# A change to a kernel

A Trainium2 kernel in raw Bass. Each change is traced through the code before it is run; then its result is given, and at the end why.

## The inputs

From the reference program:

~~~python
D_MODEL = 1024
BATCH = 1
SEQ = 256
DEPTH = 2
ATTN_HEADS = 8
HEAD_DIM = 64
ATTN_WIDTH = ATTN_HEADS * HEAD_DIM
CONV_GROUPS = 8
CONV_WIDTH = D_MODEL - ATTN_WIDTH
CONV_KERNEL = 31
MIX_IN = 3 * ATTN_WIDTH + 2 * CONV_WIDTH
ROPE_THETA = 10000.0
MOBA_BLOCK = 256
MOBA_TOPK = 3
MOBA_Q_CHUNK = 32
PEER_HEADS = 8
PEER_NKEYS = 128
PEER_EXPERTS = PEER_NKEYS * PEER_NKEYS
PEER_QDIM = 256
PEER_HALF = PEER_QDIM // 2
PEER_TOPK = 16
PEER_TOK_CHUNK = 128
DEEPNORM_ALPHA = (2 * DEPTH) ** 0.25
DEEPNORM_BETA = (8 * DEPTH) ** -0.25
LN_EPS = 1e-5
kernel_name = "hymba_moba_conformer_peer_deepnorm"
_drawn_inputs = setup_inputs
def setup_inputs(seed: int = 0) -> dict:
    key = jax.random.key(seed)
    ks = jax.random.split(key, 16)
    f32 = jnp.float32
    x = jax.random.normal(ks[0], (BATCH, SEQ, D_MODEL), f32)
    col_scale = jnp.concatenate([
        jnp.ones((2 * ATTN_WIDTH,), f32),
        jnp.full((ATTN_WIDTH,), DEEPNORM_BETA, f32),
        jnp.ones((2 * CONV_WIDTH,), f32)])
    w_in = jax.random.normal(ks[1], (DEPTH, D_MODEL, MIX_IN), f32) * D_MODEL ** -0.5 * col_scale
    conv_w = jax.random.normal(ks[2], (DEPTH, CONV_KERNEL, CONV_WIDTH), f32) * CONV_KERNEL ** -0.5
    conv_b = 0.01 * jax.random.normal(ks[3], (DEPTH, CONV_WIDTH), f32)
    conv_ln_g = 1.0 + 0.01 * jax.random.normal(ks[4], (DEPTH, CONV_WIDTH), f32)
    conv_ln_b = 0.01 * jax.random.normal(ks[5], (DEPTH, CONV_WIDTH), f32)
    w_out = jax.random.normal(ks[6], (DEPTH, D_MODEL, D_MODEL), f32) * D_MODEL ** -0.5 * DEEPNORM_BETA
    ln1_g = 1.0 + 0.01 * jax.random.normal(ks[7], (DEPTH, D_MODEL), f32)
    ln1_b = 0.01 * jax.random.normal(ks[8], (DEPTH, D_MODEL), f32)
    peer_wq = jax.random.normal(ks[9], (DEPTH, D_MODEL, PEER_HEADS * PEER_QDIM), f32) * D_MODEL ** -0.5
    peer_keys = jax.random.normal(ks[10], (DEPTH, PEER_HEADS, 2, PEER_NKEYS, PEER_HALF), f32) * PEER_HALF ** -0.5
    peer_u = jax.random.normal(ks[11], (DEPTH, PEER_EXPERTS, D_MODEL), f32) * D_MODEL ** -0.5
    peer_v = jax.random.normal(ks[12], (DEPTH, PEER_EXPERTS, D_MODEL), f32) * DEEPNORM_BETA
    ln2_g = 1.0 + 0.01 * jax.random.normal(ks[13], (DEPTH, D_MODEL), f32)
    ln2_b = 0.01 * jax.random.normal(ks[14], (DEPTH, D_MODEL), f32)
    return {"x": x, "w_in": w_in, "conv_w": conv_w, "conv_b": conv_b,
            "conv_ln_g": conv_ln_g, "conv_ln_b": conv_ln_b, "w_out": w_out,
            "ln1_g": ln1_g, "ln1_b": ln1_b, "peer_wq": peer_wq, "peer_keys": peer_keys,
            "peer_u": peer_u, "peer_v": peer_v, "ln2_g": ln2_g, "ln2_b": ln2_b}
def setup_inputs(seed=0):
    import zlib
    import numpy as np
    out = dict(_drawn_inputs(seed))
    spreads = {}
    factors = {'conv_b': 2.841, 'conv_ln_g': 3.419, 'conv_ln_b': 3.476}
    for name, (base, spread) in spreads.items():
        noise = np.random.default_rng([zlib.crc32(name.encode()), seed]).standard_normal(out[name].shape)
        drawn = base * np.exp(spread * noise) if base else spread * noise
        out[name] = __import__('jax').numpy.asarray(drawn.astype(out[name].dtype))
    for name, factor in factors.items():
        out[name] = (out[name] * factor).astype(out[name].dtype)
    return out
~~~

## The kernel

This version passes the check below. Parts that the changes do not touch are left out, as marked.

~~~python
from contextlib import ExitStack
import numpy as np
import concourse.bass as bass
from concourse import mybir
P = 128
SEQ, D, DEPTH = 256, 1024, 2
HEADS, DH = 8, 64
AW = HEADS * DH
CW = D - AW
TAPS = 31
PH, NK, TOPK = 8, 128, 16
HC = 2 * PH
ALPHA = (2 * DEPTH) ** 0.25
EPS = 1e-5
SCALE = DH ** -0.5
MASKED = -1e30
LOWEST = -3e38
TT = SEQ // P
KC = D // P
CT = CW // P
PAIRS = HEADS // 2
HALF = D // 2
AG0 = 0
QKV0 = AG0 + 2 * CT
WO0 = QKV0 + 3 * (KC // 2)
WQ0 = WO0 + KC
U0 = WQ0 + HC
V0 = U0 + NK
TILES = V0 + NK
RING = 4
HI_LEAD, LO_LEAD = 3, 2
WHI_LEAD, WLO_LEAD = 2, 1
GROUP = 8
GROUPS = SEQ // GROUP
GROUP_TILES = NK // 2 // GROUPS
TURN_GROUPS = RING // GROUP_TILES
SHIFTS, SHIFTED = 4, 3
STRIP = P // SHIFTS
WINDOW = 288
TAP_STEPS = (2, 8, 8)
assert SHIFTS * TAP_STEPS[-1] == TAPS + 1
PE_SHARE = SHIFTS * TAP_STEPS[0]
REACH = [SHIFTS * (steps - 1) + SEQ for steps in TAP_STEPS]
assert max(REACH) + SHIFTS - 1 <= WINDOW
PER_CHUNK = TAPS + 3
DVE_TAPS = ((0, 0, 4, 3, 4, 4, 4, 3), (4, 6, 4, 6, 2, 0, 6, 4))
assert sum(map(sum, DVE_TAPS)) == 2 * TAPS - PE_SHARE
PROBS_RING = 4
TURNS = NK // RING
LAST = TURNS - 1
TOP_GROUPS = 4
AT_START, AT_NORM = (20, 4), (0, 44)
KEEP_X = 5
SCORE_GROUPS = HC // TOP_GROUPS
PAIR_HEADS = 2
WIDE_TURN, EXP_TURN, CHOSEN_TURN = 7, 8, 14
ADD_LAG, GELU_LAG = RING, RING - 1
G_TURN = TURNS // 2
A_RESTS = ((1, 0, 1, 0),) * 6 + ((1, 1, 1, 0),) * 2
B_RESTS = (0, 1, 1, 0)
C_RESTS = (1, 1, 1)
PARTS = 3
SEG = NK // 2
WIDE, NARROW = 4, 4
WIDE_SUMS = WIDE * TOPK
SUMS = WIDE_SUMS + (TOPK - WIDE) * NARROW
assert (WIDE + 1) * (NARROW + 1) > TOPK
DVE_STEPS = 465
class Signal:
    def __init__(self, ctx, nc, name, per_layer, unit=1, primed=0):
        self.sem = ctx.enter_context(nc.semaphore(name))
        self.per_layer, self.unit, self.primed = per_layer, unit, primed
        self.one = (self.sem, unit)
    def __call__(self, layer, k):
        return self.sem, (layer * self.per_layer + k + self.primed) * self.unit
class Steps:
    def __init__(self, engine, sem, base, per_turn):
        self.engine, self.sem, self.per_turn = engine, sem, per_turn
        self.base, self.n = base, 0
    def __call__(self, instruction):
        instruction.then_inc(self.sem, 1)
        self.n += 1
        return self.n
    def settle(self, n=None):
        self.engine.wait_ge(self.sem, self.base + (self.n if n is None else n))
    def settle_alone(self, held):
        self.settle()
        self.engine.sem_inc(held, 1)
    def turn(self, i, per_turn):
        return Steps(self.engine, self.sem, self.base + self.n + i * per_turn, per_turn)
    def ended(self, turn, turns=1):
        assert turn.n == turn.per_turn, (turn.n, turn.per_turn)
        self.n += turns * turn.n
def build(nc, x_in, stream, keys_t, conv_p, ln_p, rope, causal, x1_dram, out):
    f32, f32r, u32, bf16 = (mybir.dt.float32, mybir.dt.float32r, mybir.dt.uint32,
                            mybir.dt.bfloat16)
    ALU, ACT = mybir.AluOpType, mybir.ActivationFunctionType
    X = mybir.AxisListType.X
    ds = bass.ds
    ctx = ExitStack()
    with ctx:
        start = (nc.sbuf_base + 31) // 32 * 32
        used = [start]
        def place(name, shape, dt=f32, at=None):
            size = int(np.prod(shape[1:])) * (2 if dt == bf16 else 4)
            if at is None:
                at = used[0]
                used[0] += size
            return nc.alloc_sbuf_tensor_at(name, shape, dt, offset=at)
        raw = place("raw", [P, RING, D])
        hi = place("hi", [P, RING, D], f32r)
        lo = place("lo", [P, RING, D], f32r)
        x_at = used[0]
        x = place("x", [P, TT, D])
        gated_a = place("gated_a", [P, PARTS, GROUP, SEG], bf16, at=x_at)
        one_hot = place("onehots", [P, GROUP, 3 * SEG], bf16, at=x_at + 3072)
        i_t = place("i_t", [P, SEQ, 3, 2], bf16, at=x_at + 6144)
        gate_rest = place("gate_rest", [P, PARTS - 1, P], at=x_at)
        used[0] = x_at + 6144 + SEQ * 3 * 2 * 2
        ident = place("ident", [P, P])
        iota = place("iota", [P, P])
        key_block = place("key_blocks", [P, 5, SEG], bf16)
        gate_part = place("gate_part", [P, GROUPS, PARTS, GROUP, 2], bf16)
        xt_at = used[0]
        xt = place("xt", [P, KC, 2, SEQ], f32r)
        ws = place("w_split", [P, RING, 2, SEQ], f32r, at=xt_at)
        ones = place("ones", [P, P])
        ident_b, tri = place("ident_b", [P, P], bf16), place("causal", [P, P], bf16)
        small = place("small", [P, 160])
        act = used[0]
        h = place("h", [P, NK * SEQ])
        assert used[0] <= nc.sbuf_top, used[0]
        h_blocks = h[:, :].rearrange("p (b t) -> p b t", t=SEQ)
        def inside(name, at, shape, dt=f32):
            assert at + int(np.prod(shape[1:])) * 4 <= NK * SEQ * 4
            return place(name, shape, dt, at=act + at)
        ln2_g, ln2_b = inside("ln2_g", 0, [P, D]), inside("ln2_b", 4096, [P, D])
        ln1_g, ln1_b = inside("ln1_g", 8192, [P, D]), inside("ln1_b", 12288, [P, D])
        rope_sb = inside("rope_sb", 16384, [P, TT, 2, DH])
        conv_sb = inside("conv_sb", 18944, [P, CT, TAPS + 3])
        u_pad = inside("u_pad", 19968, [P, CT, WINDOW])
        acc = inside("conv_acc", 24576, [P, CT, SEQ])
        xc = inside("conv_centred", 28672, [P, CT, SEQ])
        sq = inside("conv_squares", 32768, [P, CT, SEQ])
        sg = inside("sigmoid", 36864, [P, CT, SEQ])
        rstd = inside("conv_rstd", 40960, [P, 2, SEQ])
        q_sb = inside("q_rotated", 43008, [P, TT, AW])
        k_sb = inside("k_rotated", 47104, [P, TT, AW])
        m1, m2 = inside("rope_cos_part", 51200, [P, AW]), inside("rope_sin_part", 53248, [P, AW])
        v_sb = inside("v", 55296, [P, TT, AW])
        q_t = inside("q_t", 59392, [P, PAIRS, SEQ])
        k_t = inside("k_t", 63488, [P, PAIRS, SEQ])
        four_taps = inside("four_taps_of_strips", 68608, [P, SHIFTS, SHIFTED * PER_CHUNK - SHIFTS])
        tri_f = inside("causal_f", 67584, [P, P])
        pr = inside("probs", 73728, [P, PROBS_RING, 3 * P])
        p_t = inside("probs_t", 79872, [P, PROBS_RING, 3 * P])
        shifted = [inside(f"shifted_u{n}", at, [P, SHIFTS, WINDOW])
                   for n, at in enumerate((73728, 86016, 90624))]
        spread = [inside(f"spread_taps{n}", at, [P, SHIFTS, TAP_STEPS[n], STRIP])
                  for n, at in enumerate((79872, 95232, 99328))]
        mixed = inside("mixed", 104448, [P, KC, 2, SEQ], f32r)
        res = inside("residual", 120832, [P, TT, D])
        ln_spare = inside("ln_squares_unused", 86016, [P, D])
        qp_t = inside("peer_q_t", 19968, [P, HC, SEQ])
        keys_sb = inside("keys_sb", 67584, [P, HC, NK])
        s_at = (NK * 3 // 4) * SEQ * 4
        s_sb = inside("scores", s_at, [P, TT * HC * NK])
        t0 = s_at + TT * HC * NK * 4
        top_iu = inside("top_index_u", t0 + 2048, [P, TT, HC, TOPK], u32)
        sg_rest = inside("topk_rest", t0 + 4096, [P, TT, TOP_GROUPS, NK])
        top_v = inside("top_values", t0 + 9216, [P, TT, HC, TOPK])
        top_i = inside("top_index", t0 + 11264, [P, TT, HC, TOPK])
        best_v = inside("best_values", t0 + 13312, [P, TT, PH, TOPK])
        best_c = inside("best_places", t0 + 14336, [P, TT, PH, TOPK], u32)
        gate = inside("gates", t0 + 15360, [P, TT, PH, TOPK])
        comb = inside("pair_sums", t0, [P, PAIR_HEADS * TT, SUMS])
        comb_rest = inside("pair_sums_rest", t0 + 4096, [P, PAIR_HEADS * TT, SUMS])
        cmp = inside("place_matches", t0, [P, 2, TT, TOPK, TOPK])
        hit = inside("matched_keys", t0 + 4096, [P, 2, TT, TOPK, TOPK])
        def late(name, n, dt=f32):
            return inside(name, s_at + 1024 * n, [P, TT, PH, TOPK], dt)
        e1, e2, row_u, col_u = late("first_keys", 0), late("second_keys", 1), late("row_place", 2, u32), late("column_place", 3, u32)
        row_f, col_f, narrow_u, narrow_f = late("row_place_f", 4), late("column_place_f", 5), late("narrow_place", 6, u32), late("narrow_place_f", 7)
        is_narrow, place_f = late("is_narrow", 8), late("place_f", 9)
        gate_sum = inside("gate_sums", s_at + 10752, [P, TT, PH])
        gate_inv = inside("gate_inverses", s_at + 10816, [P, TT, PH])
        cut = [0]
        def piece(n):
            cut[0] += n
            assert cut[0] <= 160
            return small[:, cut[0] - n:cut[0]]
        row_max, neg_max, row_sum, row_inv = piece(16), piece(16), piece(16), piece(16)
        ln_sum, ln_mean, ln_squares = piece(2 * TT), piece(TT), piece(TT)
        ln_std, ln_rstd, eps = piece(TT), piece(TT), piece(1)
        strip_sum, strip_part = piece(STRIP), piece(STRIP)
        bank = [ctx.enter_context(nc.psum_tensor(f"bank{n}", [P, 512], f32)) for n in range(8)]
        acc_banks = bank[0:4]
        ring_banks = bank[4:8]
        ag_banks = [bank[2 * c:2 * c + 2] for c in range(CT)]
        conv_banks = {1: bank[5], 2: bank[7], 3: bank[6]}
        mean_bank, var_bank, pt_bank, pv_bank = bank[0], bank[1], bank[4], bank[5]
        score_banks = bank[6:8]
        def signal(name, per_layer, unit=1, primed=0):
            return Signal(ctx, nc, name, per_layer, unit, primed)
        raw_in = [signal(f"raw_in{j}", TILES // RING, 16) for j in range(RING)]
        hi_done = signal("hi_done", TILES)
        lo_done = [signal(f"lo_done{j}", TILES // RING) for j in range(RING)]
        tile_used = signal("tile_used", TILES, primed=RING)
        x_loaded = [signal(f"x_loaded{t}", 1, 16) for t in range(TT)]
        consts_made = signal("consts_made", 1)
        pool_setup = signal("pool_setup", 1)
        x_ready = signal("x_ready", 2 * TT, primed=2 * TT)
        xt_used = signal("first_chunks_used", 1)
        first_summed = signal("first_tokens_summed", 2)
        half_summed = signal("second_tokens_half_summed", 2)
        rope_in, ln1_in = signal("rope_in", 1, 16), signal("ln1_params_in", 2, 16)
        conv_in = signal("conv_params_in", 1, 16)
        keys_in = signal("keys_in", 1, 16)
        ln2_in = signal("ln2_params_in", 2, 16)
        xt_ps, xt_hi, xt_lo = signal("xt_ps", 8), signal("xt_hi", 8), signal("xt_lo", 8)
        sig_done, conv_u = signal("sigmoid_done", CT), signal("conv_u", CT)
        rotated, v_done = signal("rotated", 2 * TT), signal("v_done", TT)
        qk_ps, qk_done = signal("qk_t_ps", 4), signal("qk_t_done", 4)
        sc_ps = signal("scores_ps", HEADS)
        masks_made, eps_made = signal("masks_made", 2), signal("eps_made", 1)
        max_done, exp_done = signal("max_done", HEADS), signal("exp_done", 2 * HEADS)
        pr_done, pt_ps = signal("probs_done", HEADS), signal("probs_t_ps", HEADS)
        pt_done, pv_ps = signal("probs_t_done", HEADS), signal("pv_ps", PAIRS)
        mix_hi, mix_lo = signal("mixed_hi", PAIRS), signal("mixed_lo", PAIRS)
        mix_conv_hi, mix_conv = signal("mixed_conv_hi", CT), signal("mixed_conv", CT)
        acc_done, mean_ps = signal("conv_done", 1), signal("conv_mean_ps", 1)
        centred, sq_done = signal("conv_centred_done", 1), signal("conv_squares_done", 1)
        var_ps, var_done = signal("conv_var_ps", 1), signal("conv_var_done", 1)
        std_done, normed = signal("conv_std_done", 1), signal("conv_normed", CT)
        silu_done = signal("silu_done", CT)
        ln_meaned, ln_squared = signal("ln_mean", 2 * TT), signal("ln_squares", 2 * TT)
        ln_root = signal("ln_root", 2 * TT)
        x1_ready = signal("x1_ready", 2 * TT)
        x1_kept, x1_back = signal("x1_in_dram", TT, 16), signal("x1_back", TT, 16)
        u_kept = signal("u_in_dram", SHIFTED, 16)
        shifted_in = signal("shifted_u_in", SHIFTED * SHIFTS, 16)
        four_taps_in = signal("four_taps_in", SHIFTS, 16)
        strips_summed = signal("strip_sums", SHIFTS - 1)
        spread_made, conv_ps = signal("spread_taps_made", SHIFTED), signal("conv_ps", SHIFTED)
        conv_out = signal("conv_ps_out", 2)
        qp_done, sp_ps = signal("peer_q_done", HC), signal("peer_scores_ps", TT * 4)
        s_done = signal("peer_scores_done", TT * 4)
        best_done, gate_exp = signal("best_done", 1), signal("gate_exp", 1)
        chosen, chosen_ps = signal("chosen", 1), signal("chosen_t_ps", TT)
        tables = signal("chosen_tables", TT)
        n_wide = NK - RING * WIDE_TURN
        u_half, u_added = signal("u_half_kept", n_wide), signal("u_added", n_wide)
        gelu_done = signal("gelu_done", NK, primed=RING)
        hot_done, gated_done = signal("onehots_done", 2 * GROUPS), signal("gated_done", 2 * GROUPS)
        blocks_made = signal("key_blocks_made", 5)
        g_ps, w_done = signal("gate_matrix_ps", 2 * GROUPS), signal("w_done", 2 * GROUPS, primed=2)
        whi_done, wlo_done = signal("w_hi_done", NK), signal("w_lo_done", NK)
        out_done = signal("out_done", 1, 16)
        act_held = ctx.enter_context(nc.semaphore("act_held"))
        pe_held = ctx.enter_context(nc.semaphore("pe_held"))
        dve_held = ctx.enter_context(nc.semaphore("dve_held"))
        pool_held = ctx.enter_context(nc.semaphore("pool_held"))
        dve_steps = ctx.enter_context(nc.semaphore("dve_steps"))
        block = ctx.enter_context(nc.Block())
        @block.sync
        def _(sp):
            def load(turn, rows, j):
                sp.wait_ge(*lo_done[j](0, turn))
                sp.dma_start(raw[:, j, :], stream[ds((RING * rows + j) * P, P), :])\
                  .then_inc(*raw_in[j].one)
            sp.dma_start(raw[:, 0, :], stream[0:P, :]).then_inc(*raw_in[0].one)
            for t in range(TT):
                sp.dma_start(x[:, t, :], x_in[t * P:(t + 1) * P, :]).then_inc(*x_loaded[t].one)
            for j in range(1, RING):
                sp.dma_start(raw[:, j, :], stream[j * P:(j + 1) * P, :]).then_inc(*raw_in[j].one)
            turns = TILES // RING
# ... lines 277 to 307 left out
        def _(pool):
# ... lines 309 to 319 left out
            def diagonal(s):
                return ident[:, s * STRIP:(s + 1) * STRIP]
# ... lines 322 to 330 left out
            for layer in range(DEPTH):
                def w_rest(i, j):
                    pool.wait_ge(*whi_done(layer, RING * i + (j + 1)))
                    nc.gpsimd.tensor_tensor(
                        ws[:, j, 1, :], h[:, ds(i * (RING * SEQ) + j * SEQ, SEQ)],
                        ws[:, j, 0, :].bitcast(f32), ALU.subtract).then_inc(*wlo_done.one)
                with pool.Fori(0, TURNS) as i:
                    for j in range(RING):
                        w_rest(i, j)
        @block.scalar
        def _(act):
# ... lines 342 to 344 left out
            for layer in range(DEPTH):
                def head(turn, j):
                    turn, j = turn + j // RING, j % RING
                    act.wait_ge(*raw_in[j](layer, turn + 1))
                    act.wait_ge(*tile_used(layer, RING * turn + (j - RING + 1)))
                    nc.scalar.activation(hi[:, j, :], raw[:, j, :], ACT.Copy).then_inc(*hi_done.one)
                def x_heads(done):
                    for c in range(4):
                        act.wait_ge(*xt_ps(layer, done + c + 1))
                        nc.scalar.activation(
                            xt[:, 2 * c:2 * c + 2, 0, :],
                            ring_banks[c][:, :].rearrange("p (k t) -> p k t", k=2), ACT.Copy)\
                          .then_inc(*xt_hi.one)
                def root(which, t):
                    act.wait_ge(*ln_meaned(layer, TT * which + t + 1))
                    nc.scalar.activation(ln_spare[:, :], res[:, t, :], ACT.Square,
                                         bias=ln_mean[:, t:t + 1],
                                         accum_out=ln_squares[:, t:t + 1])\
                      .then_inc(*ln_squared.one)
                    act.wait_ge(*ln_squared(layer, TT * which + t + 1))
                    nc.scalar.activation(ln_std[:, t:t + 1], ln_squares[:, t:t + 1], ACT.Sqrt,
                                         scale=1.0 / D, bias=eps[:, :]).then_inc(*ln_root.one)
# ... lines 367 to 373 left out
                def qk_transposed(c):
                    act.wait_ge(*qk_ps(layer, c + 1))
                    nc.scalar.activation((q_t, k_t)[c // 2][:, 2 * (c % 2):2 * (c % 2) + 2, :],
                                         acc_banks[c][:, :]
                                         .rearrange("p (k t) -> p k t", k=2),
                                         ACT.Copy).then_inc(*qk_done.one)
                def kept_columns(n, s=0, width=WINDOW):
                    return x1_dram[0:P, n * WINDOW + s:n * WINDOW + s + width]
                def keep_u(n):
                    act.wait_ge(*conv_u(layer, CT - SHIFTED + n + 1))
                    act.dma_start(kept_columns(n), u_pad[:, CT - SHIFTED + n, :])\
                       .then_inc(*u_kept.one)
                def load_shifted(n):
                    act.wait_ge(*u_kept(layer, n + 1))
                    for s in range(SHIFTS):
                        act.dma_start(shifted[n][s * STRIP:(s + 1) * STRIP, :, 0:REACH[n]],
                                      kept_columns(n, s, REACH[n])
                                      .rearrange("(b c) t -> c b t", c=STRIP))\
                           .then_inc(*shifted_in.one)
# ... lines 393 to 406 left out
                def conv_from_ps(c):
                    act.wait_ge(*conv_ps(layer, c))
                    nc.scalar.activation(acc[:, c, :], conv_banks[c][:, 0:SEQ], ACT.Identity,
                                         scale=1.0, bias=conv_sb[:, c, TAPS:TAPS + 1])\
                      .then_inc(*conv_out.one)
# ... lines 412 to 429 left out
                def probs_transposed(g):
                    act.wait_ge(*pt_ps(layer, g + 1))
                    nc.scalar.activation(p_t[:, g % PROBS_RING, :], pt_bank[:, 0:3 * P], ACT.Copy)\
                      .then_inc(*pt_done.one)
                def pv_heads(pair):
                    act.wait_ge(*pv_ps(layer, pair + 1))
                    nc.scalar.activation(mixed[:, pair, 0, :], pv_bank[:, 0:SEQ], ACT.Copy)\
                      .then_inc(*mix_hi.one)
                def exps(g):
                    act.wait_ge(*max_done(layer, g + 1))
                    slot = g % PROBS_RING
                    for t, (c0, c1) in enumerate(((0, P), (P, 3 * P))):
                        nc.scalar.activation(pr[:, slot, c0:c1], score_banks[g % 2][:, c0:c1],
                                             ACT.Exp, scale=SCALE,
                                             bias=neg_max[:, 2 * g + t:2 * g + t + 1],
                                             accum_out=row_sum[:, 2 * g + t:2 * g + t + 1])\
                          .then_inc(*exp_done.one)
# ... lines 447 to 475 left out
                for g in range(HEADS):
# ... lines 477 to 479 left out
                    if g < 2:
                        head(0, WO0 + 2 + g)
                    if g >= 2 and g % 2 == 0:
                        pv_heads(g // 2 - 1)
                        head(0, WO0 + PAIRS + g // 2 - 1)
# ... lines 485 to 494 left out
                def score_group(c):
                    for t in range(TT):
                        act.wait_ge(*sp_ps(layer, TT * c + t + 1))
                        at = (t * HC + c * TOP_GROUPS) * NK
                        nc.scalar.activation(s_sb[:, at:at + TOP_GROUPS * NK],
                                             ring_banks[(TT * c + t) % 4][:, :], ACT.Copy)\
                          .then_inc(*s_done.one)
                for n in range(WQ0, U0):
# ... lines 503 to 506 left out
                    if n == WQ0 + KEEP_X:
                        act.wait_ge(*x1_ready(layer, 2 * TT))
                        for t in range(TT):
                            act.dma_start(x1_dram[t * P:(t + 1) * P, :], x[:, t, :])\
                               .then_inc(*x1_kept.one)
                    if n > WQ0 and (n - WQ0) % TOP_GROUPS == 0:
                        score_group((n - WQ0) // TOP_GROUPS - 1)
                nc.scalar.preload_act_table(ACT.Gelu)
                def u_block(i, j):
                    return h[:, ds(i * (RING * SEQ) + j * SEQ, SEQ)]
                def late_gelu(i, j):
                    act.wait_ge(*u_added(layer, RING * (i - WIDE_TURN) + (j + 1)))
                    act.sem_inc(act_held, 1)
                    nc.scalar.activation(u_block(i, j), u_block(i, j), ACT.Gelu)\
                      .then_inc(*gelu_done.one)
                def u_turn(i, wide=True, first=False, before_last=None, after_first=None):
                    for j in range(RING):
                        head(i + U0 // RING, j + HI_LEAD)
                        if after_first and j == 1:
                            after_first()
                        if before_last and j == RING - 1:
                            before_last()
                        act.wait_ge(*tile_used(layer, RING * i + (U0 + j + 1)))
# ... lines 530 to 537 left out
                def last_gelus(i):
                    for j in range(RING - GELU_LAG, RING):
                        late_gelu(i, j)
# ... lines 541 to 557 left out
                def w_head(i, j):
                    i, j = i + j // RING, j % RING
                    act.wait_ge(*tile_used(layer, RING * i + (V0 + j - RING + 1)))
                    nc.scalar.activation(ws[:, j, 0, :], h[:, ds(i * (RING * SEQ) + j * SEQ, SEQ)],
                                         ACT.Copy).then_inc(*whi_done.one)
                def first_w_heads():
                    act.wait_ge(*w_done(layer, GROUPS))
                    act.wait_ge(*xt_used(layer, 1))
                    for b in range(WHI_LEAD):
                        nc.scalar.activation(ws[:, b, 0, :], h[:, b * SEQ:(b + 1) * SEQ],
                                             ACT.Copy).then_inc(*whi_done.one)
                u_turn(LAST, before_last=first_w_heads)
                last_gelus(LAST)
                def v_turn(i):
                    for j in range(RING):
                        head(i + V0 // RING, j + HI_LEAD)
                        w_head(i, j + WHI_LEAD)
                with act.Fori(0, G_TURN - 1) as i:
                    v_turn(i)
                for j in range(RING):
                    head(G_TURN - 1 + V0 // RING, j + HI_LEAD)
                    if j + WHI_LEAD == RING:
                        act.wait_ge(*w_done(layer, 2 * GROUPS))
                    w_head(G_TURN - 1, j + WHI_LEAD)
                act.wait_ge(*x1_kept(layer, TT))
                for t in range(TT):
# ... lines 584 to 591 left out
                for j in range(RING):
                    if j + HI_LEAD < RING:
                        head(LAST + V0 // RING, j + HI_LEAD)
                    if j + WHI_LEAD < RING:
                        w_head(LAST, j + WHI_LEAD)
                nc.scalar.preload_act_table(ACT.Sqrt)
                root(1, 0)
# ... lines 599 to 603 left out
        def _(dve):
# ... lines 605 to 619 left out
            for layer in range(DEPTH):
                step = Steps(dve, dve_steps, layer * DVE_STEPS, DVE_STEPS)
                def rest(turn, j):
                    turn, j = turn + j // RING, j % RING
                    dve.wait_ge(*hi_done(layer, RING * turn + (j + 1)))
                    vec.tensor_tensor(lo[:, j, :], raw[:, j, :], hi[:, j, :].bitcast(f32),
                                      ALU.subtract).then_inc(*lo_done[j].one)
                def add_halves(i, j):
                    dve.wait_ge(*u_half(layer, RING * (i - WIDE_TURN) + (j + 1)))
                    here = h[:, ds(i * (RING * SEQ) + j * SEQ, SEQ)]
                    vec.tensor_tensor(here, ring_banks[j][:, 0:SEQ], here, ALU.add)\
                       .then_inc(*u_added.one)
                def x_rests(done):
                    for c in range(4):
                        dve.wait_ge(*xt_hi(layer, done + c + 1))
                        vec.tensor_tensor(xt[:, 2 * c:2 * c + 2, 1, :],
                                          ring_banks[c][:, :].rearrange("p (k t) -> p k t", k=2),
                                          xt[:, 2 * c:2 * c + 2, 0, :].bitcast(f32),
                                          ALU.subtract).then_inc(*xt_lo.one)
                def layer_norm(which, gain, shift, last):
                    halves = [slice(c * HALF, (c + 1) * HALF) for c in range(2)]
                    def summed(t, c):
                        cols = halves[c]
                        step(vec.scalar_tensor_tensor(
                            res[:, t, cols], x[:, t, cols], ALPHA, acc_banks[2 * t + c][:, :],
                            ALU.mult, ALU.add,
                            accum_out=ln_sum[:, 2 * t + c:2 * t + c + 1]))
# ... lines 647 to 656 left out
                    def scaled_shift(t):
                        dve.wait_ge(*ln_root(layer, TT * which + t + 1))
                        step(vec.reciprocal(ln_rstd[:, t:t + 1], ln_std[:, t:t + 1]))
                        step.settle()
                        for cols in halves:
                            vec.scalar_tensor_tensor(
                                x[:, t, cols], x[:, t, cols], ln_rstd[:, t:t + 1],
                                shift[:, cols], ALU.mult, ALU.add).then_inc(*last.one)
# ... lines 665 to 762 left out
                def row_maxima(g):
                    dve.wait_ge(*sc_ps(layer, g + 1))
                    for t, (c0, c1) in enumerate(((0, P), (P, 3 * P))):
                        step(vec.reduce_max(row_max[:, 2 * g + t:2 * g + t + 1],
                                            score_banks[g % 2][:, c0:c1], X))
                    step.settle()
                    vec.tensor_scalar(neg_max[:, 2 * g:2 * g + 2], row_max[:, 2 * g:2 * g + 2],
                                      -SCALE, None, ALU.mult).then_inc(*max_done.one)
# ... lines 771 to 780 left out
                def pv_rests(pair):
                    dve.wait_ge(*mix_hi(layer, pair + 1))
                    vec.tensor_tensor(mixed[:, pair, 1, :], pv_bank[:, 0:SEQ],
                                      mixed[:, pair, 0, :].bitcast(f32), ALU.subtract)\
                       .then_inc(*mix_lo.one)
                def conv_rest(c):
                    dve.wait_ge(*mix_conv_hi(layer, c + 1))
                    vec.tensor_tensor(mixed[:, PAIRS + c, 1, :], sq[:, c, :],
                                      mixed[:, PAIRS + c, 0, :].bitcast(f32), ALU.subtract)\
                       .then_inc(*mix_conv.one)
# ... lines 791 to 816 left out
                for g in range(HEADS):
                    if g + 1 < HEADS:
                        normalise(g + 1)
                    if g + 2 < HEADS:
                        row_maxima(g + 2)
                    if g >= 2 and g % 2 == 0:
                        pv_rests(g // 2 - 1)
                    if g < 3:
# ... lines 825 to 834 left out
                def more_rests(count):
                    for n in range(made[0], made[0] + count):
                        rest(0, n)
                        if n - ADD_LAG >= U0 + RING * WIDE_TURN:
                            add_halves((n - ADD_LAG - U0) // RING, n % RING)
                    made[0] += count
# ... lines 841 to 894 left out
                def whole(t):
                    return t[:, :, :, :]
# ... lines 897 to 929 left out
                for e in range(PH):
                    for half, place in enumerate((row_f, col_f)):
                        step(vec.tensor_tensor(
                            cmp[:, half], place[:, :, e, :][:, :, :, None].to_broadcast(
                                [P, TT, TOPK, TOPK]), number, ALU.is_equal))
                    more_rests(C_RESTS[0])
# ... lines 936 to 993 left out
                def u_rest(i, j, alone=False):
                    rest(i + U0 // RING, j + LO_LEAD)
                    if not alone:
                        add_halves(i + (j + LO_LEAD) // RING - ADD_LAG // RING,
                                   (j + LO_LEAD) % RING)
                def u_rests(i):
                    for j in range(RING):
                        u_rest(i, j)
# ... lines 1002 to 1023 left out
                def gate_block(seg, i, k):
                    dve.wait_ge(*g_ps(layer, seg * GROUPS + TURN_GROUPS * i + (k + 1)))
                    here = h_blocks[:, seg * SEG:(seg + 1) * SEG,
                                    ds(i * (TURN_GROUPS * GROUP) + k * GROUP, GROUP)]
                    src = (acc_banks, ring_banks)[seg][k % 2][:, :]
                    vec.tensor_tensor(here, src.rearrange("p (t b) -> p b t", b=SEG), here,
                                      ALU.mult).then_inc(*w_done.one)
                def gate_turn(seg, i, following, first=False):
                    for k in range(TURN_GROUPS):
# ... lines 1033 to 1036 left out
                        for j in range(GROUP_TILES):
                            if seg == 0:
                                u_rest(i + G_TURN, GROUP_TILES * k + j, first and k == 0)
                            else:
                                rest(i + V0 // RING, GROUP_TILES * k + j + LO_LEAD)
                            if after and j == 0:
                                gated(*after)
                one_hots(0, 0, 0)
# ... lines 1045 to 1070 left out
        def _(pe):
# ... lines 1072 to 1076 left out
            for layer in range(DEPTH):
                def keep_clock(count, t):
                    for n in range(count):
                        c, k = n % 4, n // 4 % 2
                        mm(ring_banks[c][:, k * SEQ + t * P:k * SEQ + (t + 1) * P],
                           ident_b[:, :], tri[:, :], start=True, stop=True)
# ... lines 1083 to 1094 left out
                def weight(part, slot, k):
                    return (hi, lo)[part][:, slot, k * P:(k + 1) * P]
                def tile_by_x(slot, dst):
                    for k in range(KC):
                        mm(dst, weight(0, slot, k), xt[:, k, 0, :], start=k == 0, stop=False)
                        mm(dst, weight(0, slot, k), xt[:, k, 1, :], start=False, stop=False)
                        last = mm(dst, weight(1, slot, k), xt[:, k, 0, :], start=False,
                                  stop=k == KC - 1)
                    last.then_inc(*tile_used.one)
                def first_by_x(n0, dsts, before):
                    for n, dst in enumerate(dsts, n0):
                        pe.wait_ge(*hi_done(layer, n + 1))
                        for k in range(KC):
                            if n == n0 and k % 2 == 0:
                                pe.wait_ge(*xt_hi(layer, before + k // 2 + 1))
                            mm(dst, weight(0, n % RING, k), xt[:, k, 0, :], start=k == 0,
                               stop=False)
                    for n, dst in enumerate(dsts, n0):
                        for k in range(KC):
                            if n == n0 and k % 2 == 0:
                                pe.wait_ge(*xt_lo(layer, before + k // 2 + 1))
                            mm(dst, weight(0, n % RING, k), xt[:, k, 1, :], start=False,
# ... lines 1117 to 1122 left out
                def tokens_by_tile(t, slot, stationary, chunks, banks, first, final):
                    for n, (k, col, c) in enumerate(chunks):
                        dst, cols = banks[c][:, :], slice(col, col + HALF)
                        begin = first and n < len(banks)
                        end = final and n >= len(chunks) - len(banks)
                        mm(dst, stationary(0, t, k), hi[:, slot, cols], start=begin, stop=False)
                        mm(dst, stationary(0, t, k), lo[:, slot, cols], start=False, stop=False)
                        last = mm(dst, stationary(1, t, k), hi[:, slot, cols], start=False,
                                  stop=end)
                    return last
                def by_tile(slot, stationary, chunks, banks, first, final):
                    for t in range(TT):
                        last = tokens_by_tile(t, slot, stationary, chunks, banks[t], first, final)
                    last.then_inc(*tile_used.one)
                def last_tiles(wait, stationary):
                    halves = [(0, 0, 0), (0, HALF, 1)]
                    def piece_of(t, j, chunks):
                        return tokens_by_tile(
                            t, j, lambda part, t, k: stationary(part, t, j), chunks,
                            model_banks[t], False, j == RING - 1)
# ... lines 1143 to 1153 left out
                def x_part(part, t, k):
                    return xt[:, k, part, t * P:(t + 1) * P]
                def mixed_part(part, t, k):
                    return mixed[:, k, part, t * P:(t + 1) * P]
# ... lines 1158 to 1169 left out
                early = 2 if layer else 1
                first_by_x(AG0, [ag_banks[0][e][:, 0:SEQ] for e in range(early)], 0)
                for n in range(AG0 + early, QKV0):
                    pe.wait_ge(*lo_done[n % RING](layer, n // RING + 1))
                    tile_by_x(n % RING, ag_banks[(n - AG0) // 2][(n - AG0) % 2][:, 0:SEQ])
                def conv_chunk(n):
                    pe.wait_ge(*spread_made(layer, n + 1))
                    pe.wait_ge(*shifted_in(layer, SHIFTS * (n + 1)))
                    dst = conv_banks[CT - SHIFTED + n]
                    for k in range(TAP_STEPS[n]):
                        for b in range(SHIFTS):
                            last = mm(dst[b * STRIP:(b + 1) * STRIP, 0:SEQ], spread[n][:, b, k, :],
                                      shifted[n][:, b, SHIFTS * k:SHIFTS * k + SEQ],
                                      start=k == 0, stop=k == TAP_STEPS[n] - 1)
                    last.then_inc(*conv_ps.one)
                def qkv_tile(n):
                    g, m = (n - QKV0) // 4, (n - QKV0) % 4
                    pe.wait_ge(*lo_done[n % RING](layer, n // RING + 1))
                    by_tile(n % RING, x_part, [(2 * m, 0, 0), (2 * m + 1, HALF, 0)],
                            [[bank[2 * g]], [bank[2 * g + 1]]], m == 0, m == 3)
                for m in range(KC):
                    if m % 4 == 0:
                        pe.wait_ge(*conv_u(layer, m // 4 + 1))
                    qkv_tile(QKV0 + m)
                    if m == 0:
                        pe.wait_ge(*conv_u(layer, CT))
                    if m in (0, 2, 4):
                        conv_chunk(m // 2)
                    if m == KC - 2:
                        qk_transposed(0)
                        qk_transposed(1)
                def scores(g):
                    if g >= 2:
                        pe.wait_ge(*exp_done(layer, 2 * (g - 1)))
                    dst = score_banks[g % 2]
                    rows = slice(DH * (g % 2), DH * (g % 2) + DH)
                    mm(dst[:, 0:P], ident_b[:, :], tri[:, :], start=True, stop=False)
                    mm(dst[:, 0:P], q_t[rows, g // 2, 0:P], k_t[rows, g // 2, 0:P],
                       start=False, stop=True)
                    mm(dst[:, P:3 * P], q_t[rows, g // 2, P:2 * P], k_t[rows, g // 2, :],
                       start=True, stop=False)
                    mm(dst[:, 2 * P:3 * P], ident_b[:, :], tri[:, :], start=False, stop=True)\
                      .then_inc(*sc_ps.one)
                def probs_transposed(g):
                    pe.wait_ge(*pr_done(layer, g + 1))
                    if g >= 1:
                        pe.wait_ge(*pt_done(layer, g))
                    for c in range(3):
                        last = nc.tensor.transpose(pt_bank[:, c * P:(c + 1) * P],
                                                   pr[:, g % PROBS_RING, c * P:(c + 1) * P],
                                                   ident[:, :])
                    last.then_inc(*pt_ps.one)
                def weighted_values(pair):
                    if pair:
                        pe.wait_ge(*mix_lo(layer, pair))
                    for e in range(2):
                        g = 2 * pair + e
                        pe.wait_ge(*pt_done(layer, g + 1))
                        rows, cols = slice(DH * e, DH * e + DH), slice(g * DH, (g + 1) * DH)
                        mm(pv_bank[rows, 0:SEQ], v_sb[:, 0, cols],
                           p_t[:, g % PROBS_RING, 0:2 * P], start=True, stop=False)
                        last = mm(pv_bank[rows, P:SEQ], v_sb[:, 1, cols],
                                  p_t[:, g % PROBS_RING, 2 * P:3 * P], start=False, stop=True)
                    last.then_inc(*pv_ps.one)
                def conv_project(c, t):
                    n = WO0 + c
                    pe.wait_ge(*mix_conv(layer, c + 1))
                    pe.wait_ge(*lo_done[n % RING](layer, n // RING + 1))
                    last = tokens_by_tile(t, n % RING, mixed_part,
                                          [(PAIRS + c, 0, 0), (PAIRS + c, HALF, 1)],
                                          model_banks[t], c == 0, False)
                    if t == TT - 1:
                        last.then_inc(*tile_used.one)
                pe.wait_ge(*qk_done(layer, 2))
                pe.wait_ge(*conv_out(layer, 2))
                pe.wait_ge(*acc_done(layer, 1))
                for c in range(CT):
                    last = mm(mean_bank[:, 0:SEQ], ones[:, :], acc[:, c, :], start=c == 0,
                              stop=c == CT - 1)
                last.then_inc(*mean_ps.one)
                qkv_tile(WO0 - 4)
                pe.wait_ge(*sq_done(layer, 1))
                for c in range(CT):
                    last = mm(var_bank[:, 0:SEQ], ones[:, :], sq[:, c, :], start=c == 0,
                              stop=c == CT - 1)
                last.then_inc(*var_ps.one)
                qkv_tile(WO0 - 3)
                qk_transposed(2)
                qk_transposed(3)
                qkv_tile(WO0 - 2)
                pe.wait_ge(*qk_done(layer, 4))
                scores(0)
                scores(1)
                qkv_tile(WO0 - 1)
                conv_project(0, 0)
                pe.wait_ge(*v_done(layer, TT))
                for g in range(HEADS):
                    probs_transposed(g)
                    if g + 2 < HEADS:
                        scores(g + 2)
                    if g >= 2 and g % 2 == 0:
                        weighted_values(g // 2 - 1)
                    if g + 1 < HEADS:
                        conv_project((g + 1) // TT, (g + 1) % TT)
                def attention_ready(c):
                    n = WO0 + CT + c
                    if c == 1:
                        weighted_values(PAIRS - 1)
                    pe.wait_ge(*mix_lo(layer, c + 1))
                    pe.wait_ge(*lo_done[n % RING](layer, n // RING + 1))
                last_tiles(attention_ready, lambda part, t, c: mixed_part(part, t, c))
                def key_scores(c):
                    pe.wait_ge(*qp_done(layer, TOP_GROUPS * (c + 1)))
                    pe.wait_ge(*keys_in(layer, 1))
                    for t in range(TT):
                        if c >= 2:
                            pe.wait_ge(*s_done(layer, TT * (c - 2) + t + 1))
                        for k in range(TOP_GROUPS):
                            g = TOP_GROUPS * c + k
                            last = mm(ring_banks[(TT * c + t) % 4][:, k * NK:(k + 1) * NK],
                                      qp_t[:, g, t * P:(t + 1) * P], keys_sb[:, g, :],
                                      start=True, stop=True)
                        last.then_inc(*sp_ps.one)
                transpose_x(x1_ready, 0, AT_NORM)
                first_by_x(WQ0, [acc_banks[e][:, 0:SEQ] for e in range(2)], 4)
                for n in range(WQ0 + 2, U0):
                    pe.wait_ge(*lo_done[n % RING](layer, n // RING + 1))
                    if n >= WQ0 + 4:
                        pe.wait_ge(*qp_done(layer, n - WQ0 - 3))
                    tile_by_x(n % RING, acc_banks[(n - WQ0) % 4][:, 0:SEQ])
                    if n > WQ0 and (n - WQ0) % TOP_GROUPS == 0:
                        key_scores((n - WQ0) // TOP_GROUPS - 1)
                def u_ready(i, j):
                    pe.wait_ge(*lo_done[j](layer, i + (U0 // RING + 1)))
                def u_tile(i, j):
                    u_ready(i, j)
                    pe.wait_ge(*gelu_done(layer, RING * i + (j - RING + 1)))
                    tile_by_x(j, ring_banks[j][:, 0:SEQ])
                def wide_u_tile(i, j, bank_free, last_of_x=False):
                    u_ready(i, j)
                    pe.wait_ge(*bank_free)
                    dst = ring_banks[j]
                    for k in range(KC):
                        w_hi, w_lo = hi[:, j, k * P:(k + 1) * P], lo[:, j, k * P:(k + 1) * P]
                        both = xt[:, k, :, :].rearrange("p s t -> p (s t)")
                        if k:
                            mm(dst[:, 0:SEQ], w_lo, xt[:, k, 0, :], start=False, stop=False)
                        last = mm(dst[:, :], w_hi, both, start=k == 0, stop=k == KC - 1)
                        if k == 0:
                            last = mm(dst[:, 0:SEQ], w_lo, xt[:, k, 0, :], start=False, stop=False)
                        if last_of_x and k == WHI_LEAD - 1:
                            last.then_inc(*xt_used.one)
                    last.then_inc(*tile_used.one)
                def later_u_tile(i, j, last_of_x=False):
                    wide_u_tile(i, j, u_added(layer, RING * (i - WIDE_TURN) + (j - RING + 1)),
                                last_of_x)
                def gate_matrices(seg, i, k):
                    pe.wait_ge(*gated_done(layer, seg * GROUPS + TURN_GROUPS * i + (k + 1)))
                    pe.wait_ge(*w_done(layer, seg * GROUPS + TURN_GROUPS * i + (k - 1)))
                    for t in range(GROUP):
                        dst = (acc_banks, ring_banks)[seg][k % 2][:, t * SEG:(t + 1) * SEG]
                        for part in range(PARTS):
                            last = mm(dst, one_hot[:, t, SEG:], gated_a[:, part, t, :],
                                      start=part == 0, stop=part == PARTS - 1)
                    last.then_inc(*g_ps.one)
                for j in range(RING):
                    pe.wait_ge(*s_done(layer, TT * (SCORE_GROUPS - 2) + j + 1))
                    u_tile(0, j)
                    if j == 0:
                        key_scores(SCORE_GROUPS - 1)
                with pe.Fori(1, WIDE_TURN) as i:
                    for j in range(RING):
                        u_tile(i, j)
                for j in range(RING):
                    wide_u_tile(WIDE_TURN, j,
                                gelu_done(layer, RING * (WIDE_TURN - 1) + (j + 1)))
                with pe.Fori(WIDE_TURN + 1, CHOSEN_TURN) as i:
                    for j in range(RING):
                        later_u_tile(i, j)
                pe.wait_ge(*chosen(layer, 1))
                for t in range(TT):
                    for c, src in enumerate((e1, e2, gate)):
                        last = nc.tensor.transpose(
                            bank[t][:, c * P:(c + 1) * P],
                            src[:, t].rearrange("p g k -> p (g k)"), ident[:, :])
                    last.then_inc(*chosen_ps.one)
                with pe.Fori(CHOSEN_TURN, G_TURN) as i:
                    for j in range(RING):
                        later_u_tile(i, j)
                with pe.Fori(0, TURNS - G_TURN - 1) as i:
                    for j in range(RING):
                        if j % GROUP_TILES == 0:
                            gate_matrices(0, i, j // GROUP_TILES)
                        later_u_tile(i + G_TURN, j)
                for j in range(RING):
                    if j % GROUP_TILES == 0:
                        gate_matrices(0, TURNS - G_TURN - 1, j // GROUP_TILES)
                    later_u_tile(LAST, j, j == RING - 1)
                def v_part(j):
                    return lambda part, t, k: ws[:, j, part, t * P:(t + 1) * P]
                def v_turn(i, first=False, gates=False):
                    for j in range(RING):
                        if gates and j % GROUP_TILES == 0:
                            gate_matrices(1, i, j // GROUP_TILES)
                        v_ready(i, j)
                        by_tile(j, v_part(j), [(0, 0, 0), (0, HALF, 1)], model_banks,
                                first and j == 0, False)
                def v_ready(i, j):
                    pe.wait_ge(*lo_done[j](layer, i + (V0 // RING + 1)))
                    pe.wait_ge(*wlo_done(layer, RING * i + (j + 1)))
                pe.wait_ge(*u_added(layer, n_wide - 2))
                v_turn(0, first=True, gates=True)
                with pe.Fori(1, G_TURN) as i:
                    v_turn(i, gates=True)
                with pe.Fori(G_TURN, LAST) as i:
                    v_turn(i)
                last_tiles(lambda j: v_ready(LAST, j), lambda part, t, j: v_part(j)(part, t, 0))
def rope_table():
    inv = np.power(np.float32(10000.0), -np.arange(0, DH, 2, dtype=np.float32) / DH)
    ang = np.arange(SEQ, dtype=np.float32)[:, None] * inv[None, :].astype(np.float32)
    cos, sin = np.cos(ang), np.sin(ang)
    both = np.stack([np.concatenate([cos, cos], 1), np.concatenate([-sin, sin], 1)], 1)
    return both.reshape(TT, P, 2, DH).transpose(1, 0, 2, 3).astype(np.float32)
def causal_table():
    tri = np.where(np.arange(P)[None, :] <= np.arange(P)[:, None], 0.0, MASKED)
    return np.concatenate([tri, np.zeros((P, P)), tri], 1).astype(np.float32)
def kernel(x, w_in, conv_w, conv_b, conv_ln_g, conv_ln_b, w_out, ln1_g, ln1_b,
           peer_wq, peer_keys, peer_u, peer_v, ln2_g, ln2_b):
    import concourse.bacc as bacc
    from concourse.bass_utils import run_bass_kernel_spmd
    w_in, w_out, peer_wq, peer_u, peer_v = map(np.asarray, (w_in, w_out, peer_wq, peer_u, peer_v))
    L = DEPTH
    ag = w_in[:, :, 3 * AW:].reshape(L, KC, P, 2, CT, P).transpose(0, 4, 3, 2, 1, 5)
    qkv = w_in[:, :, :3 * AW].reshape(L, KC // 2, 2, P, 3, AW).transpose(0, 4, 1, 3, 2, 5)
    wq = peer_wq.reshape(L, KC, P, HC, P).transpose(0, 3, 2, 1, 4)
    u = peer_u.reshape(L, NK, NK, KC, P).transpose(0, 1, 4, 3, 2)
    stream = np.concatenate([ag.reshape(L, -1, D), qkv.reshape(L, -1, D), w_out,
                             wq.reshape(L, -1, D), u.reshape(L, -1, D),
                             peer_v.reshape(L, -1, D)], axis=1).reshape(-1, D)
    keys_t = np.asarray(peer_keys).transpose(0, 4, 1, 2, 3).reshape(L * P, HC * NK)
    conv_p = np.concatenate([np.asarray(conv_w), np.asarray(conv_b)[:, None],
                             np.asarray(conv_ln_g)[:, None], np.asarray(conv_ln_b)[:, None]], 1)
    conv_p = conv_p.reshape(L, TAPS + 3, CT, P).transpose(0, 3, 2, 1).reshape(L * P, -1)
    ln_p = np.stack([np.asarray(a) for a in (ln1_g, ln1_b, ln2_g, ln2_b)], 1).reshape(L * 4, D)
    arrays = {
        "x": np.asarray(x).reshape(SEQ, D), "stream": stream, "keys_t": keys_t, "conv_p": conv_p,
        "ln_p": ln_p, "rope": rope_table().reshape(P, -1), "causal": causal_table(),
    }
    arrays = {name: np.ascontiguousarray(a) for name, a in arrays.items()}
    nc = bacc.Bacc("TRN2", target_bir_lowering=False, num_devices=1)
    args = [nc.dram_tensor(f"in_{name}", a.shape, mybir.dt.float32, kind="ExternalInput").ap()
            for name, a in arrays.items()]
    result = nc.dram_tensor("result", (SEQ, D), mybir.dt.float32, kind="ExternalOutput").ap()
    x1_dram = nc.dram_tensor("x1_kept", (SEQ, D), mybir.dt.float32, kind="Internal").ap()
    build(nc, *args, x1_dram, result)
    r = run_bass_kernel_spmd(nc, [{f"in_{name}": a for name, a in arrays.items()}], core_ids=[0])
    return np.asarray(r.results[0]["result"]).reshape(1, SEQ, D)
~~~

## The check

Each version is built for the chip and then run in the instruction-level simulator with its race detector on. The run must end, and the outputs must be finite and agree with the reference within bounds. A version can fail by a data race, a semaphore race, a deadlock, NaN or inf, wrong values, a read of memory that it has not written, or a refusal by the build. The simulator fills memory that was never written with NaN and refuses most reads of bytes that still belong to an earlier tile.

## Change 1, to the kernel above

~~~diff
--- before.py
+++ after.py
@@ -121,9 +121,10 @@
         iota = place("iota", [P, P])
         key_block = place("key_blocks", [P, 5, SEG], bf16)
         gate_part = place("gate_part", [P, GROUPS, PARTS, GROUP, 2], bf16)
+        used[0] += 384
         xt_at = used[0]
         xt = place("xt", [P, KC, 2, SEQ], f32r)
-        ws = place("w_split", [P, RING, 2, SEQ], f32r, at=xt_at)
+        ws = place("w_split", [P, RING, 2, SEQ], f32r, at=xt_at + 256)
         ones = place("ones", [P, P])
         ident_b, tri = place("ident_b", [P, P], bf16), place("causal", [P, P], bf16)
         small = place("small", [P, 160])
~~~

### Trace

1. The diff has two hunks in the placement code. `used[0] += 384` moves `xt`, `ones`, `ident_b`, `tri`, `small` and `h` (with everything inside it) up 384 bytes per partition. `ws` goes from `at=xt_at` to `at=xt_at + 256`. No semaphore, bank, shape or loop changes.

2. Space, in bytes. `raw`, `hi` and `lo` take 3 x 16384 = 49152. The `x` region takes 6144 + 3072 = 9216, giving 58368. `ident` 512, `iota` 512, `key_block` 640 and `gate_part` 3072 give 63104. The gap gives 63488, `xt` (16384) gives 79872, and `ones` 512, `ident_b` and `tri` 512, `small` 640 give 81536. `h` at 131072 gives 212608. The Trainium skill's SBUF page puts the usable size at about 208 KiB, or 212992, which leaves 384 bytes for `start`. The value of `nc.sbuf_base` is not printed. Nothing printed shows `assert used[0] <= nc.sbuf_top` failing.

3. Alignment. 384 and 256 are multiples of 32, so every fp32 or bf16 start stays aligned. `inside` offsets are relative to `act`, so they keep their mutual layout. This move alone changes no overlap.

4. Layout of the alias, relative to `xt_at`. Chunk k of `xt` holds bytes 2048k to 2048k+2048. Slot j of `ws` holds 256+2048j to 2304+2048j, high part first, 1024 bytes each.
   - Slot 0: high 256-1280, low 1280-2304.
   - Slot 1: high 2304-3328, low 3328-4352.
   - Slot 2: high 4352-5376, low 5376-6400.
   - Slot 3: high 6400-7424, low 7424-8448.

   All stay below 16384, so `ones` is not touched. Slot 1 now reaches 256 bytes into chunk 2 (4096-6144).

5. Question: are chunks 0 and 1 free when ACT writes the first high parts? `first_w_heads` waits `xt_used(layer, 1)`. PE raises it in `later_u_tile(LAST, j, j == RING - 1)` at `k == WHI_LEAD - 1`, that is k = 1, on the last matmul of that chunk. Matmuls complete in program order, so chunks 0 and 1 have been read. ACT's writes, 256-1280 and 2304-3328, lie inside those two chunks: closed by that wait.

6. Question: are the low parts equally covered? Pool's `w_rest(0, 0)` waits `whi_done(layer, 1)` and writes 1280-2304, in chunks 0 and 1, which is covered. `w_rest(0, 1)` waits `whi_done(layer, 2)` and writes `ws[:, 1, 1, :]`, bytes 3328-4352. Its last 256 bytes are `xt[:, 2, 0, 0:64]`.

7. Who still reads those bytes? In the last U tile PE goes on to k = 2 after raising `xt_used`: it reads `xt[:, k, 0, :]` with `w_lo` and `both` with `w_hi`. The chain to Pool is PE k=1, then `xt_used`, ACT copies of b = 0 and 1, `whi_done` 2, Pool write. No link includes PE's k = 2 matmuls.

8. Could another wait supply the order? `first_w_heads` also waits `w_done(layer, GROUPS)`, whose final gate matrix is issued before the last pair of U tiles, so it does not cover the last tile. In `u_turn(LAST)`, the `head` call before it at j = 3 targets slot 2 of the next turn and waits for the U tile in slot 2, not slot 3. The wait `tile_used(layer, RING * i + (U0 + j + 1))` for the last tile comes after `before_last()`, hence after both `whi_done` increments. Part of `u_turn` is left out, but the printed lines place the call there. Pool's printed loop has only the `whi_done` wait. The write and the reads are unordered.

9. Later slots. ACT's first V `head(V0 // RING, 3)` waits `tile_used` at V0, meaning every U tile is done, before `w_head(0, 2)`. So slots 2 and 3, including slot 3's spill into chunk 4, and every later `ws` write are ordered after the whole of `xt`.

10. Next layer. ACT's `x_heads` waits `xt_ps` from PE transposes that follow `last_tiles` in the PE program, so the earlier `ws` matmuls are complete. Pool's reads of the high parts precede `wlo_done`, which PE awaited. The shift opens nothing here; `transpose_x` itself is left out.

11. Weighing: the build probably accepts the 384 bytes, with the unprinted base as a small doubt. The fault met first is Pool's low-part write of slot 1 over the first 64 columns of `xt` chunk 2, while the last U tile's k = 2 matmuls are unordered with it. By time PE would usually read first, since two ACT copies and a Pool start intervene, so values may come out right; the missing order holds on every schedule. The forecast is a data race on SBUF, already in layer 0.

Verdict before the run: it fails with a data race (chance of passing: 6 in 100).

### Result

The version failed with a data race.

~~~text
RaceCondition: Single-core race (core 0)
WRITE(w_split_62) without proper synchronization with prior op READ(xt_61) which is PE instruction #4151, but this WRITE is only synchronized with PE instructions through #4150.
Prior Instruction I-7593 :  PE Matmult out=[dt.float32@bank7_set:[[512, 128], [1, 256]]] in=[dt.float32r@xt_61_set+1024:[[4096, 128], [1, 256]], dt.float32r@lo_51_set+3328:[[4096, 128], [1, 128]]] start_tensor_calc=False stop_tensor_calc=False tile_size=(128, 128) tile_position=(0, 0) 
Current Instruction I-416 :  PL TensorTensor out=[dt.float32r@w_split_62_set+768:[[2048, 128], [1, 256]]] in=[dt.float32@h_67_set:R[Pool_tmp_421][[32768, 128], [1, 256]], dt.float32@w_split_62_set+512:[[2048, 128], [1, 256]]] op=AluOpType.subtract  update:S[w_lo_done]++1
  Fi
~~~

## Trying a fix

Step 7 found this: `w_split_62_set+768` is the slot 1 low part that `PL TensorTensor` writes, and `xt_61_set+1024` is chunk 2, read by PE #4151 with `lo_51_set+3328` (slot 3, k = 2). #4150 ends k = 1. The message is cut at `Fi`.

~~~diff
--- before.py
+++ after.py
@@ -1319,5 +1319,5 @@
                         if k == 0:
                             last = mm(dst[:, 0:SEQ], w_lo, xt[:, k, 0, :], start=False, stop=False)
-                        if last_of_x and k == WHI_LEAD - 1:
+                        if last_of_x and k == WHI_LEAD:
                             last.then_inc(*xt_used.one)
                     last.then_inc(*tile_used.one)
~~~

`xt_used` now rises on the k = 2 `w_hi` matmul, after both reads of chunk 2. Slots 0 and 1 end at byte 4352, inside chunks 0 to 2, so the ACT copies and Pool writes follow those reads. The signal still rises once per layer, and PE needs nothing from ACT between k = 1 and k = 2. Slots 2 and 3 wait for all U tiles. A left-out line remains a small risk. Chance of passing: 94 in 100.

The patched version passed the check.

The run confirms that the reported race is gone and the check passes; the patched version was not run on a chip. The patch cures the fault and keeps both edits of the change. It gives up the overlap of the first two ACT copies with the last U tile's k = 2 matmuls, although their high parts lie in chunks 0 and 1. A further wait in Pool before the slot 1 subtract would be another place.

## Why change 1 failed

The rule that decides the case, that engines are ordered only through semaphores, is in the Trainium skill's architecture page. Before the change slot 1 of `ws` ended at exactly 4096, the end of chunk 1, so the release at `k == WHI_LEAD - 1` was late enough for both early slots. A chip has the same unordered write and may read overwritten `xt`; the harm depends on timing and was not run.

The trace in hindsight. The forecast was right. Steps 6 and 7 decided it, and they hold. Step 1 is false in one detail that changes nothing: the printed diff has one hunk, which holds two edits.

Recounted: 63104, 63488, 79872, 81536 and 212608 bytes, the slot bounds, and the 32 groups behind `w_done(layer, GROUPS)` all hold.

The result settles the doubt of step 2, since the build accepted the space. Step 8 leaned on a partly omitted `u_turn`, and step 10 on the omitted `transpose_x`; the patched version's pass shows no further race there. That PE would "usually read first" was a guess.

To carry over. When a buffer aliased onto another is shifted, recount in bytes which chunks each early-written slot covers, low parts included, and check that each write is ordered, by the release semaphore or by another wait, after the last read of every chunk it touches.
